# A change to a kernel

A Trainium2 kernel in Tile. Each change is traced through the code before it is run; then its result is given, and at the end why.

## The inputs

From the reference program:

~~~python
D_MODEL = 1024
BATCH = 1
SEQ = 256
DEPTH = 1
CHUNK = 64
Q_BLOCK = 128
HEAD_DIM = 64
D_MIX = D_MODEL
SB_HEADS = 8
SB_WIDTH = SB_HEADS * HEAD_DIM
RW_WIDTH = D_MIX - SB_WIDTH
RW_HEADS = RW_WIDTH // HEAD_DIM
DECAY_LORA = 64
AAA_LORA = 64
GATE_LORA = 128
RW_PROJ = 3 * RW_WIDTH + DECAY_LORA + AAA_LORA + GATE_LORA
PROJ_WIDTH = 3 * SB_WIDTH + RW_PROJ
D_FF = 2816
FFN_HALF = 0.5
RMS_EPS = 1e-6
LNX_EPS = 64e-5
GRID_W = 64
CTX_LEN = 256
EPS = 1e-6
N_HEADS = 8
HEAD_DIM_2 = D_MODEL // 16
QK_W = N_HEADS * 2 * HEAD_DIM_2
V_W = N_HEADS * 2 * HEAD_DIM_2
ATTN_SCALE = HEAD_DIM_2 ** -0.5
ROT_FREQS = HEAD_DIM_2 // 4
ROPE_BASE = 10000.0
LAMBDA_STD = 0.1
F_GROUPS = 4
F_GROUP_DIM = D_MODEL // 8
F_W = F_GROUPS * F_GROUP_DIM
Q_OFF = 0
K_OFF = Q_OFF + QK_W
V_OFF = K_OFF + QK_W
F_OFF = V_OFF + V_W
GA_OFF = F_OFF + F_W
GF_OFF = GA_OFF + D_MODEL
PROJ_W = GF_OFF + D_MODEL
N_GROUPS = 4
EXPERTS_PER_GROUP = 4
N_EXPERTS = N_GROUPS * EXPERTS_PER_GROUP
def setup_inputs(seed=0):
    out = dict(first_inputs(seed))
    for name, value in second_inputs(seed + 1).items():
        if name != "x":
            out[name + "_2"] = value
    return out
def setup_inputs(seed=0):
    import zlib
    import numpy as np
    out = dict(_drawn_inputs(seed))
    spreads = {}
    factors = {'sb_q_norm': 3.624,
     'sb_k_norm': 3.914,
     'rw_w2': 5.597,
     'rw_a0': 3.681,
     'rw_k_k': 4.615,
     'rw_k_a': 3.308,
     'rw_ln_w': 3.91,
     'rw_ln_b': 8.0,
     'norm_ffn2': 3.319,
     'b_mod_2': 3.524,
     'norm1_g_2': 8.0,
     'norm2_g_2': 6.545,
     'lam_q1_2': 64.0,
     'lam_k1_2': 64.0,
     'lam_q2_2': 5.192,
     'lam_k2_2': 4.702,
     'subln_g_2': 8.0,
     'b_router_group_2': 8.0,
     'b_router_expert_2': 8.0,
     'final_g_2': 8.106}
    for name, (base, spread) in spreads.items():
        noise = np.random.default_rng([zlib.crc32(name.encode()), seed]).standard_normal(out[name].shape)
        drawn = base * np.exp(spread * noise) if base else spread * noise
        out[name] = __import__('jax').numpy.asarray(drawn.astype(out[name].dtype))
    for name, factor in factors.items():
        out[name] = (out[name] * factor).astype(out[name].dtype)
    return out
~~~

## The kernel

This version passes the check below. Parts that the changes do not touch are left out, as marked.

~~~python
import itertools
import math
from contextlib import ExitStack
import numpy as np
import concourse.bass as bass
import concourse.tile as tile
from concourse import mybir
F32 = mybir.dt.float32
F32R = mybir.dt.float32r
I32 = mybir.dt.int32
AF = mybir.ActivationFunctionType
OP = mybir.AluOpType
AX = mybir.AxisListType
PSUM = bass.MemoryType.PSUM
T, D, FF = 256, 1024, 2816
EPS = 1e-6
KAP = math.exp(-0.5)
BIG = 1024.0
LAM_INIT = 0.8 - 0.6 * math.exp(0.0)
VEC = {}
_n = 0
for _k, _w in (("n1", 8), ("nm", 8), ("n2", 8), ("g1n", 8), ("g2n", 8), ("sbq", 1), ("sbk", 1),
# ... lines 23 to 26 left out
NV = _n
# ... lines 28 to 74 left out
CFG = dict(
# ... lines 76 to 79 left out
    hp=100, hot={"r": 100, "c": 50, "w": 100, "a": 50},
# ... lines 81 to 85 left out
    raw=4, hi=3, fp=1, f0=(1, 0), mi=13, ri=5, hn=(9, 11),
# ... lines 87 to 89 left out
    moe={"4": 4, "xe": 2, "oh": 2, "h": 3, "1": 2, "m": 16}, raws=(5, 4, 4))
class Stop(Exception):
    pass
def body(tc, I, out, dbg=None, stop=None, R=None):
    nc = tc.nc
    es = ExitStack()
    with es:
        try:
            _body(tc, nc, es, I, out, dbg or {}, stop, dict(CFG, **(R or {})))
        except Stop:
            pass
def _body(tc, nc, es, I, out, dbg, stop, R):
    pool = lambda name, bufs, **k: es.enter_context(tc.tile_pool(name=name, bufs=bufs, **k))
# ... lines 103 to 107 left out
    split = hs.enter_context(tc.tile_pool(name="split", bufs=1, reuse_waits="tile"))
    ph = ExitStack()
    es.enter_context(ph)
    PE, ACT, DVE, POOL = nc.tensor, nc.scalar, nc.vector, nc.gpsimd
    P = {"s": "", "tag": {"a": "s", "b": "s", "p": "r", "g": "r"}, "ps": 0, "n": 0, "n2": 0, "busy": False}
    gens, prio = {}, {}
    def phase(name):
        ph.close()
        P["pool"] = ph.enter_context(tc.tile_pool(name=name, bufs=1, reuse_waits="tile"))
        P["psum"] = ph.enter_context(tc.tile_pool(name="ps" + name, bufs=1, space=PSUM, reuse_waits="tile"))
        P["pairs"] = name == "mid"
        P["b"] = R[name]
        return P["pool"]
    def a4(name, dt=F32):
        return P["att"].tile([128, 1024], dt, name=name, tag="a4", bufs=R["att"]["4"])
    def a2(name, dt=F32):
        return P["att"].tile([128, 512], dt, name=name, tag="a2", bufs=R["att"]["2"])
    def alloc(kind, w, name, dt, tag=None):
        if kind == "2" and P.get("ffn2"):
            return a2(name, dt)
        t = (P["tag"].get(P["s"], P["s"]) if tag is None else tag) + kind
        if t not in P["b"]:
            t = kind
        return P["pool"].tile([128, w], dt, name=name, tag="k" + t, bufs=P["b"][t])
    def t4(name, dt=F32, tag=None):
        return alloc("4", 1024, name, dt, tag)
    def t2(name, dt=F32, tag=None):
        return alloc("2", 512, name, dt, tag)
    def t1(name, dt=F32, tag=None):
        return alloc("1", 256, name, dt, tag)
    def sm(name, w=16):
        assert w <= 32
        return alloc("m", 32, name, F32, None)[:, :w]
    def pa(name):
        t = pp.tile([128, 512], F32, name=name, tag="A", bufs=4)
        return t
    def pc(name, t):
        t = P["psum"].tile([128, 1024], F32, name=name, tag=t, bufs=1)
        return t
    def grab(keep=0):
        while len(P["free"]) <= keep:
            yield True
        return P["free"].pop()
    def pc2(name, t=None):
        if t is None:
            P["n2"] += 1
            t = "CD"[P["n2"] % 2]
        if P["pairs"]:
            t = pc(name, t)
            return [t[:, 0:512], t[:, 512:1024]]
        return [P["psum"].tile([128, 512], F32, name=name, tag=f"{t}{n}", bufs=1) for n in range(2)]
    def start(key, g, off=None):
        gens[key], prio[key] = g, None if off is None else tc.cur_priority + off
    def step(key, n=None):
        s0, p0 = P["s"], tc.cur_priority
        P["s"] = key
        if prio[key] is not None:
            tc.cur_priority = prio[key]
        run(gens[key], n)
        P["s"] = s0
        if prio[key] is not None:
            prio[key] = tc.cur_priority
            tc.cur_priority = p0
    def f32(ap):
        return ap.bitcast(F32)
    def dump(name, ap):
        if name in dbg:
            nc.gpsimd.dma_start(dbg[name], ap)
    def tables(name):
        tc.keep_in_program_order(ACT.preload_act_table_set(name + "_and_others"))
    def mark(name):
        if stop == name:
            raise Stop()
    mm = PE.matmul
    def mm3(o, l, r, first, last):
        mm(o, l[0], r[0], start=first, stop=False)
        mm(o, l[0], r[1], start=False, stop=False)
        mm(o, l[1], r[0], start=False, stop=last)
    nraw = [0]
    def raw_tile():
        return st.tile([128, 2048], F32, name="raw", tag="raw", bufs=R["raw"])
    def load_rows(src, k):
        n, i = R["raws"], nraw[0] % sum(R["raws"])
        if i < n[0]:
            raw = P["raw1"].tile([128, 2048], F32, name="rawa", tag="rawa", bufs=n[0])
        elif i < n[0] + n[1]:
            raw = raw_tile()
        else:
            raw = P["raw2"].tile([128, 2048], F32, name="rawb", tag="rawb", bufs=n[2])
        nraw[0] += 1
        nc.sync.dma_start(raw, src.rearrange("(p k) n -> p (k n)", k=k))
        return raw
    def load(src, nk, n, parts=1):
        raw = raw_tile()
        rv, sv = raw[:, :nk * n].rearrange("p (k n) -> p k n", k=nk), src.rearrange("(k p) n -> p k n", p=128)
        m = nk // parts
        for i in range(parts):
            nc.sync.dma_start(rv[:, m * i:m * i + m], sv[:, m * i:m * i + m])
        return raw
    def split_w(raw, i, sub=None, later=False):
        hi, lo = (split.tile([128, 1024], F32R, name=n, tag=n, bufs=R["hi"]) for n in ("hi", "lo"))
        r = raw[:, 1024 * i:1024 * i + 1024]
        with tc.high_priority(R["hp"] if P["ps"] else 1):
            ACT.activation(hi, r, AF.Copy)
            low = lambda: (sub or DVE).tensor_tensor(lo, r, f32(hi), op=OP.subtract)
            if not later:
                low()
        return hi, lo, low
    def picker(hl_, n):
        per = 1024 // n
        def w(k):
            s_ = slice(n * (k % per), n * (k % per) + n)
            return hl_[k // per][0][:, s_], hl_[k // per][1][:, s_]
        return w
    def chunk(src, nk, n):
        raw = load(src, nk, n)
        return picker([split_w(raw, i) for i in range(nk * n // 1024)], n)
    def cols(w, c0, n, k0=0, nk=8):
        return chunk(w[k0 * 128:(k0 + nk) * 128, c0:c0 + n], nk, n)
    def fm256(w, c0, h, l, nk=8, wk=None, ps=None):
        wk = wk() if wk else cols(w, c0, 256, 0, nk)
        ps = pa("pj") if ps is None else ps
        for f in range(2):
            for k in range(nk):
                wh, wl = wk(k)
                s_ = slice(128 * f, 128 * f + 128)
                mm3(ps[:, 256 * f:256 * f + 256], (wh[:, s_], wl[:, s_]), (h(k), l(k)), k == 0, k == nk - 1)
        return ps
# ... lines 236 to 240 left out
        ps = pa("pj")
# ... lines 242 to 250 left out
    def proj_tm_steps(w, c0, h, l, ps):
        for kh in range(2):
# ... lines 253 to 256 left out
            for k in range(4):
                K = 4 * kh + k
# ... lines 259 to 266 left out
    def wait(name):
        return -max(R["w"][name], 0.01)
    def follow(streams, order):
        late = []
        def advance(k):
            P["s"] = k
            p0, off = tc.cur_priority, R["hot"].get(k, 0)
            tc.cur_priority = p0 - off
            c = next(streams[k], None)
            tc.cur_priority += off
            return c is not True
        def retry():
            for k in dict.fromkeys(late):
                while k in late and advance(k):
                    late.remove(k)
# ... lines 282 to 298 left out
    def proj_tm(w, c0, h, l, ps, pre=None):
        for kh in range(2):
            wk = pre[kh]() if pre else cols(w, c0, 512, 4 * kh, 4)
            for k in range(4):
                K = 4 * kh + k
                wh, wl = wk(k)
                for b in range(2):
                    s = slice(128 * b, 128 * b + 128)
                    mm(ps[b], h(K)[:, s], wh, start=K == 0, stop=False)
                    mm(ps[b], h(K)[:, s], wl, start=False, stop=False)
                    mm(ps[b], l(K)[:, s], wh, start=False, stop=K == 7)
            yield
    def last3(wk, lh, ps, first, last):
        for b in range(len(ps)):
            for n in range(2):
                s_ = slice(512 * n, 512 * n + 512)
                for f in range(2):
                    wh, wl = wk(f)
                    mm3(ps[b][n], lh(f, b), (wh[:, s_], wl[:, s_]), first and f == 0, last and f == 1)
    def down256(w, j, lh, ps, first, last, by_block=False):
# ... lines 319 to 332 left out
    def yield_value(g):
        while True:
            try:
                next(g)
            except StopIteration as e:
                return e.value
    def run(g, n=None):
        k = 0
        while n is None or k < n:
            try:
                next(g)
            except StopIteration:
                return False
            k += 1
        return True
    c1 = cp.tile([128, CST1.shape[1]], F32, name="c1")
    vec = cp.tile([128, NV], F32, name="vec")
    C = lambda k: c1[:, OFF1[k][0]:OFF1[k][0] + OFF1[k][1]]
    V = lambda k, i=0, n=1: vec[:, VEC[k][0] + i:VEC[k][0] + i + n]
    x = []
    nc.sync.dma_start(vec, I["vecs"])
    for b in range(2):
        xb = cp.tile([128, D], F32, name=f"x{b}")
# ... lines 356 to 358 left out
    ones = cp.tile([128, 128], F32, name="ones")
    POOL.memset(ones, 1.0)
    ident = cp.tile([128, 128], F32, name="ident")
    POOL.affine_select(out=ident, in_=ones, pattern=[[1, 128]], compare_op=OP.is_equal, fill=0.0, base=0,
                       channel_multiplier=-1)
    H = [cp.tile([128, 1024], F32R, name=f"H{i}") for i in range(4)]
    K4 = [cp.tile([128, 1024], F32, name=f"K{i}") for i in range(4)]
    nhalf = cp.tile([128, 32], F32, name="nhalf")
    POOL.memset(nhalf, -0.5)
    nones = cp.tile([128, 128], F32, name="nones")
    POOL.memset(nones, -1.0)
    tt = DVE.tensor_tensor
    top, bot = slice(0, 64), slice(64, 128)
    halves = (top, bot)
    def rsqrt(o, ss, scale, eps, n):
        ms = sm("ms", n)
        DVE.tensor_scalar(ms, ss, scale, eps, op0=OP.mult, op1=OP.add)
        POOL.tensor_tensor(o, ms, nhalf[:, :n], op=OP.pow)
    def mean_square(o, xb, scratch):
        ss, ms = sm("ss", 2), sm("ms", 1)
        for n in range(2):
            s_ = slice(512 * n, 512 * n + 512)
            ACT.activation(scratch[:, s_], xb[:, s_], AF.Square, scale=1.0 / 32, accum_out=ss[:, n:n + 1])
        POOL.tensor_scalar(ms, ss[:, 0:1], EPS, ss[:, 1:2], op0=OP.add, op1=OP.add)
        POOL.tensor_tensor(o, ms, nhalf[:, :1], op=OP.pow)
    def normed(xs, name):
        res, rss = [], []
        for b in range(2):
            xn, rs = t4(name), sm("rs", 1)
            mean_square(rs, xs[b], xn)
            res.append(xn)
            rss.append(rs)
        for b in range(2):
            for n in range(2):
                s_ = slice(512 * n, 512 * n + 512)
                DVE.tensor_scalar(res[b][:, s_], xs[b][:, s_], rss[b], None, op0=OP.mult)
        return res
    def hl(name, tag=None):
        if tag == "H":
            h, l = H[0:2], H[2:4]
        else:
            h = [t4(name + "h", F32R, tag) for _ in range(2)]
            l = [t4(name + "l", F32R, tag) for _ in range(2)]
        v = lambda ts: (lambda k: ts[k // 4][:, 256 * (k % 4):256 * (k % 4) + 256])
        return v(h), v(l)
    def tslot(pss, k):
        return pss[(0, 2, 1, 3)[k % 4]][:, 256 * (k // 4):256 * (k // 4) + 256]
# ... lines 406 to 422 left out
    def split2(dh, dl, src):
        ACT.activation(dh, src, AF.Copy)
        tt(dl, src, f32(dh), op=OP.subtract)
# ... lines 426 to 429 left out
        part = lambda t, n: t[:, 512 * n:512 * n + 512]
        def square(b, n):
            ACT.activation(part(xn[b], n), part(xs[b], n), AF.Square, scale=1.0 / 32, accum_out=ss[b][:, n:n + 1])
        def rstd(b):
            ms = sm("ms", 1)
            POOL.tensor_scalar(ms, ss[b][:, 0:1], EPS, ss[b][:, 1:2], op0=OP.add, op1=OP.add)
            POOL.tensor_tensor(rs[b], ms, nhalf[:, :1], op=OP.pow)
        def scaled(b, n):
            DVE.tensor_scalar(part(xn[b], n), part(xs[b], n), rs[b], None, op0=OP.mult)
        def transposed(b):
            for k in range(8):
                PE.transpose(tslot(pss, k)[:, 128 * b:128 * b + 128], xn[b][:, 128 * k:128 * k + 128], ident)
        with tc.manual_schedule(engines={mybir.EngineType.Activation, mybir.EngineType.DVE, mybir.EngineType.Pool}):
# ... lines 443 to 464 left out
            def low(k):
                if bias is None:
                    DVE.scalar_tensor_tensor(l(k), tslot(pss, k), sc(k), f32(h(k)), op0=OP.mult, op1=OP.subtract)
                else:
                    tt(l(k), ts[k], f32(h(k)), op=OP.subtract)
# ... lines 470 to 486 left out
    def swiglu(xs, g, wg, wu, wd, pre=None):
# ... lines 488 to 495 left out
        acc = [pc2("acc") for _ in range(2)]
        nch = FF // 256
        pend = None
        def down(j, hT, order=False):
            s_ = lambda f, b: slice(256 * f + 128 * b, 256 * f + 128 * b + 128)
            down256(wd, j, lambda f, b: (hT[0][:, s_(f, b)], hT[1][:, s_(f, b)]), acc, j == 0, j == nch - 1, order)
# ... lines 502 to 517 left out
        def add(b, n):
            o = xs[b][:, 512 * n:512 * n + 512]
            DVE.scalar_tensor_tensor(o, acc[b][n], 0.5, o, op0=OP.mult, op1=OP.add)
        M["evac"] = add
        yield
    SC = cp.tile([128, 8, 32], F32, name="SC")
    def silu_c():
        POOL.memset(SC, 0.0)
        for r, nm in ((0, "c"), (1, "cc")):
            ACT.activation(SC[:, :, r], V(nm, 0, 8), AF.Silu)
    modF = cp.tile([128, 3, 4, 4, 2], F32, name="modF")
    sh2p, sc2p, n2p = (cp.tile([128, 8], F32, name=n) for n in ("sh2p", "sc2p", "n2p"))
# ... lines 530 to 534 left out
        tt(t, t, mrow[c], op=OP.add)
# ... lines 536 to 547 left out
    def mod_bcast(hl_, j):
        pg, q = pa("gbp"), slice(32 * j, 32 * j + 1)
        for n in range(2):
            mm(pg, onesr[q], hl_[n][q], start=n == 0, stop=n == 1, tile_position=(32 * j, 0))
        return pg
    w2i = I["w_in_2"]
    col = lambda t: (lambda k: t[:, k:k + 1])
    def modv(name, v, r, norm=None):
        t = cp.tile([128, 8], F32, name=name)
        src = modF[:, v // 2, :, 2 * (v % 2):2 * (v % 2) + 2, r].rearrange("p b j -> p j b")
        tv = t.rearrange("p (j b) -> p j b", j=2)
        if norm is None:
            DVE.tensor_copy(tv, src)
        else:
            DVE.tensor_scalar(tv, src, 1.0, None, op0=OP.add)
            tt(t, t, V(norm, 0, 8), op=OP.mult)
        mods[name] = t
    mod_src = lambda c, k: I["w_mod_2"][128 * k:128 * k + 128, 2048 * c:2048 * c + 2048]
    loaded, todo = {}, [(c, k) for c in range(3) for k in range(8)]
    def mod_load():
        c, k = todo.pop(0)
        loaded[c, k] = [(a4 if "att" in P else t4)("wm") for _ in range(2)]
        for n in range(2):
            nc.sync.dma_start(loaded[c, k][n], mod_src(c, k)[:, 1024 * n:1024 * n + 1024])
    def modulation():
        mrs = [cp.tile([128, 512], F32, name=f"modr{i}") for i in range(2)]
        for c in range(3):
            mr = mrs[c % 2]
            for kh in range(2):
                ps = pa("modp")
                for k in range(4 * kh, 4 * kh + 4):
                    wm = loaded.pop((c, k), None)
                    if wm is None:
                        todo.remove((c, k))
                        raw = st.tile([128, 2048], F32, name="raw", tag="raw", bufs=R["raw"])
# ... lines 583 to 640 left out
    def context_values(n):
        h, l = hl("", "H")
        ps = [pa("vcp") for _ in range(2)]
        yield from proj_tm_steps(w2i, 2048 + 512 * n, h, l, ps)
        for b in range(2):
            ACT.activation(K4[2 + b][:, 512 * n:512 * n + 512], ps[b], AF.Copy)
# ... lines 647 to 651 left out
    for i, _ in enumerate(swiglu(x, gain("n1"), I["ffn1_gate"], I["ffn1_up"], I["ffn1_down"], pre)):
        if i > 1 and i % 2 and len(loaded) < R["m1"]:
            mod_load()
    FIRST = (0, 256)
# ... lines 656 to 667 left out
    omu = cp.tile([128, 14], F32, name="omu")
    DVE.tensor_scalar(omu, V("mu", 0, 14), -1.0, 1.0, op0=OP.mult, op1=OP.add)
    def shift_mix(ps, xo, mu0):
        uom = [(ps[:, 256 * j:256 * j + 256], xo[:, 256 * j:256 * j + 256], mu0 + j) for j in range(2)]
        for u, o, m in uom:
            ACT.activation(o, u, AF.Copy, scale=omu[:, m:m + 1])
        for u, o, m in uom:
            DVE.scalar_tensor_tensor(o[:, 1:], u[:, 0:255], V("mu", m), o[:, 1:], op0=OP.mult, op1=OP.add)
    def done():
        M["h"] = M.get("h", 0) + 1
    def win256(c):
        return psq[c] if c in psq else (yield from fm256_steps(win, c, M["hT"], M["lT"]))
    def proj4(c0, mu0, name, xo=None):
        xo = xo or t4(name)
        for i in range(2):
            ps = yield from win256(c0 + 256 * i)
            shift_mix(ps, xo[:, 512 * i:512 * i + 512], mu0 + 2 * i)
        M[name] = xo
        done()
    def rwkv():
        hT, lT = M["hT"], M["lT"]
# ... lines 689 to 692 left out
        ps = yield from win256(3072)
# ... lines 694 to 731 left out
        DVE.tensor_tensor_scan(cs, E1, sw, 0.0, op0=OP.mult, op1=OP.add)
        tt(sw, cs, sw, op=OP.subtract)
# ... lines 734 to 739 left out
        tt(kk, kk, sq, op=OP.mult)
# ... lines 741 to 746 left out
        tt(kf, kf, xK, op=OP.mult)
        tt(av, kk, av, op=OP.mult)
# ... lines 749 to 759 left out
        LM = [[t4("LM") for _ in range(2)] for _ in range(2)]
# ... lines 761 to 781 left out
        A, TD = t1("A"), t1("TD")
# ... lines 783 to 789 left out
        Q = t2("Q")
# ... lines 791 to 798 left out
        X = t2("X")
# ... lines 800 to 806 left out
        def mm32(ps, l, r):
            for n in range(16):
                for g in range(4):
                    p_ = slice(32 * g, 32 * g + 32)
                    mm(ps[p_, 32 * n:32 * n + 32], l[p_, 32 * n:32 * n + 32], r[p_, 32 * n:32 * n + 32],
                       start=True, stop=True, tile_position=(32 * g, 32 * g))
        ps = pa("zp")
# ... lines 814 to 817 left out
        ps = pa("tp")
# ... lines 819 to 821 left out
        tt(T2, Tm, ps, op=OP.add)
        Tm = T2
        TT = t2("TT")
        DVE.transpose(TT, Tm)
        yield wait("t")
        TF = t4("TF")
        tf = TF.rearrange("p (n t) -> p n t", t=64)
        POOL.memset(TF, 0.0)
        Z = t2("Z")
# ... lines 831 to 854 left out
        XV = []
        for c in range(4):
# ... lines 857 to 863 left out
            X = t1("XV")
# ... lines 865 to 870 left out
        for c in range(4):
            X = XV[c]
# ... lines 873 to 892 left out
            if c < 3:
# ... lines 894 to 900 left out
                if c:
                    SP = t1("SP")
# ... lines 903 to 918 left out
            if c < 3:
                S = Sn
# ... lines 921 to 930 left out
    def side():
# ... lines 932 to 955 left out
        for i in range(2):
            B = t4("BKt")
# ... lines 958 to 1031 left out
        hT, lT = M["hT"], M["lT"]
# ... lines 1033 to 1072 left out
        def causal(t):
            for u in range(2):
                v = t[:, 384 * u:384 * u + 384].rearrange("p (n t) -> p n t", t=128)[:, 0:3:2, :]
                POOL.affine_select(out=v, in_=v, pattern=[[0, 2], [1, 128]], compare_op=OP.is_gt, fill=0.0, base=0,
                                   channel_multiplier=-1)
# ... lines 1078 to 1129 left out
    def rows_tm(w, h, l, ps, js=range(4)):
        for j in js:
            down256(w, j, lambda f, b: (h(2 * j + f)[:, 128 * b:128 * b + 128], l(2 * j + f)[:, 128 * b:128 * b + 128]),
                    ps, j == 0, j == 3, j == 3)
# ... lines 1134 to 1149 left out
        acc = M["acc"] = [None, None]
# ... lines 1151 to 1184 left out
    def mod_steps():
        yield wait("m0")
        for _ in range(R["nm"]):
            if next(gens["m"], True):
                break
            yield 0.95
            yield wait("m")
    with tc.manual_schedule(engines={mybir.EngineType.PE}):
# ... lines 1193 to 1196 left out
    acc = M["acc"]
    P["ps"] = 0
    for b in range(2):
        for n in range(2):
            o = x[b][:, 512 * n:512 * n + 512]
            tt(o, acc[b][n], o, op=OP.add)
        dump(f"x2_{b}", x[b])
    phase("blk")
    att = ExitStack()
    es.enter_context(att)
    P["att"] = att.enter_context(tc.tile_pool(name="att", bufs=1, side="right", reuse_waits="tile"))
    P["ffn2"] = True
    for i, _ in enumerate(swiglu(x, lambda k: V("n2", k), I["ffn2_gate"], I["ffn2_up"], I["ffn2_down"])):
        if i == 0:
            run(context_values(1))
        if i > 1 and i % 2 and todo:
            mod_load()
    P["ffn2"] = False
    sc1, sh1 = mods["sc1"], mods["sh1"]
    hT, lT, *w0 = lead(x, [w2i[512 * i:512 * i + 512, 1024:1536] for i in range(2)], 4, 512, col(sc1), col(sh1), M["evac"])
    M.clear()
    for b in range(2):
        dump(f"x3_{b}", x[b])
    run(gens["m"])
    lams = t1("lams")[0:1]
    nc.sync.dma_start(lams, I["lams"])
    l2 = sm("l2", 2)[0:1]
    lv = lams.rearrange("p (a b d) -> p a b d", a=2, b=2)
    lpp = t1("lpp")[0:1, 0:128].rearrange("p (a d) -> p a d", a=2)
    tt(lpp, lv[:, :, 0, :], lv[:, :, 1, :], op=OP.mult)
    DVE.tensor_reduce(l2, lpp, axis=AX.X, op=OP.add)
# ... lines 1228 to 1230 left out
    DVE.tensor_scalar(nl, nl, LAM_INIT, None, op0=OP.subtract)
    ps = pa("nlp")
    mm(ps[:, 0:1], ones[0:1, :], nl, start=True, stop=True)
    nlam = cp.tile([128, 1], F32, name="nlam")
    DVE.tensor_copy(nlam, ps[:, 0:1])
    cA, cB = t4("cA"), a2("cB")
    nc.sync.dma_start(cA, I["cst2"][:, 0:1024])
    nc.sync.dma_start(cB, I["cst2"][:, 1024:1536])
    C2 = lambda k: (cA if OFF2[k][0] < 1024 else cB)[:, OFF2[k][0] % 1024:OFF2[k][0] % 1024 + OFF2[k][1]]
    def rope(ps, b, o, scale):
        cosb = C2("cos")[:, 64 * b:64 * b + 64][:, None, :].to_broadcast([128, 8, 64])
        sv = C2("sin")[:, 64 * b:64 * b + 64].rearrange("p (a r f) -> p a r f", a=2, r=2)
        pv = ps.rearrange("p (h a r f) -> p h a r f", h=8, a=2, r=2)
        t = a2("ropet")
        tv = t.rearrange("p (h a r f) -> p h a r f", h=8, a=2, r=2)
        for r in range(2):
            tt(tv[:, :, :, r, :], pv[:, :, :, 1 - r, :], sv[:, :, r, :][:, None].to_broadcast([128, 8, 2, 16]), op=OP.mult)
        tt(o.rearrange("p (h d) -> p h d", h=8), ps.rearrange("p (h d) -> p h d", h=8), cosb, op=OP.mult)
        tt(o, o, t, op=OP.add)
    QT, KlT, Vl = [], [], []
    def qk_proj(c0, dst, scale, w0=None):
        pend = None
        def tr(ro):
            q = a4("qk2T")
            for jj in range(2):
                pt = pa("qkt")
                for j in range(2):
                    for b in range(2):
                        PE.transpose(pt[:, 256 * j + 128 * b:256 * j + 128 * b + 128],
                                     ro[b][:, 256 * jj + 128 * j:256 * jj + 128 * j + 128], ident)
                ACT.activation(q[:, 512 * jj:512 * jj + 512], pt, AF.Copy, scale=scale)
            dst.append(q)
        for n in range(2):
            ps = pc2("qkp")
            yield from proj_tm(w2i, c0 + 512 * n, hT, lT, ps, None if n else w0)
            ro = []
            for b in range(2):
                o = a2("ro")
                rope(ps[b], b, o, scale)
                ro.append(o)
            if pend:
                tr(pend)
# ... lines 1273 to 1275 left out
    def v_proj():
        Vl.extend([a4("Vl") for _ in range(2)])
        for n in range(2):
            ps = pc2("vlp")
            yield from proj_tm(w2i, 2048 + 512 * n, hT, lT, ps)
            for b in range(2):
                ACT.activation(Vl[b][:, 512 * n:512 * n + 512], ps[b], AF.Copy)
# ... lines 1283 to 1292 left out
    tl = lambda t, h: t[h // 4][:, 256 * (h % 4):256 * (h % 4) + 256]
    vsrc = lambda kb, h: (Vc[kb] if kb < 2 else Vl[kb - 2])[:, 128 * h:128 * h + 128]
    side_n = [0]
    def side_bank():
        side_n[0] += 1
        return P["psum"].tile([128, 512], F32, name="pj", tag=f"D{side_n[0] % 2}", bufs=1)
# ... lines 1299 to 1301 left out
    def attention():
        pav = {}
        def front(h, qb):
            p, ss = [], sm("sse", 2)
            sc = [pa("scp") for _ in range(2)]
            for n, kT in enumerate((KcT, KlT)):
                for ps, half in zip(sc, halves):
                    mm(ps[:, 256 * n:256 * n + 256], tl(QT, h)[half, 128 * qb:128 * qb + 128], tl(kT, h)[half],
                       start=True, stop=True)
            for i, ps in enumerate(sc):
                mx = sm("mx", 1)
                DVE.tensor_reduce(mx, ps, axis=AX.X, op=OP.max, negate=True)
                e = a2("pe")
                ACT.activation(e, ps, AF.Exp, bias=mx, accum_out=ss[:, i:i + 1])
                p.append(e)
            rc, cf = sm("rc", 2), sm("cf", 1)
            DVE.reciprocal(rc, ss)
# ... lines 1319 to 1321 left out
        def back(h, qb, a, rc):
            if h % 4 == 0:
                if qb == 0:
                    pav["t"] = pc2("pav", "C")
                pav[qb] = pav["t"][qb]
            pt = pa("aT")
            for kb in range(4):
                PE.transpose(pt[:, 128 * kb:128 * kb + 128], a[:, 128 * kb:128 * kb + 128], ident)
            aT = a2("aT")
            ACT.activation(aT, pt, AF.Copy)
# ... lines 1332 to 1337 left out
        def norm(n):
            for b in range(2):
                rs = sm("rs8", 4)
                rsqrt(rs, ss8[b][:, 4 * n:4 * n + 4], 1.0 / 128, EPS, 4)
                hv = heads[b][:, 512 * n:512 * n + 512].rearrange("p (h d) -> p h d", h=4)
                tt(hv, hv, rs[:, :, None].to_broadcast([128, 4, 128]), op=OP.mult)
        def turn(n):
            ps = [side_bank() for _ in range(2)]
            for b in range(2):
                for k in range(4):
                    o = 256 * (k // 2) + 128 * b
                    PE.transpose(ps[k % 2][:, o:o + 128], heads[b][:, 512 * n + 128 * k:512 * n + 128 * k + 128], ident)
            h_, l_ = t4("aTh", F32R), t4("aTl", F32R)
            for k in range(4):
                src, o = ps[k % 2][:, 256 * (k // 2):256 * (k // 2) + 256], slice(256 * k, 256 * k + 256)
                ACT.activation(h_[:, o], src, AF.Copy, scale=sub)
                DVE.scalar_tensor_tensor(l_[:, o], src, sub, f32(h_[:, o]), op0=OP.mult, op1=OP.subtract)
            aT_.append((h_, l_))
        prev = None
        for h in range(8):
# ... lines 1358 to 1378 left out
    def fourier():
        fT = t4("fT")
        for i in range(2):
            ACT.activation(fT[:, 512 * i:512 * i + 512], fm256(w2i, 3072 + 256 * i, hT, lT, ps=side_bank()), AF.Copy)
            yield
        AB = [t4("AB") for _ in range(2)]
        for b in range(2):
            for gg in range(2):
                ps = pa("fft")
                for g in range(2):
                    G = 2 * gg + g
# ... lines 1390 to 1393 left out
        for gg in range(2):
            ps = pa("fft2")
            for g in range(2):
                G = 2 * gg + g
# ... lines 1398 to 1406 left out
        for i in range(4):
            sg = t2("sg")
            ACT.activation(sg, fm256(w2i, 4608 + 256 * i, hT, lT, ps=side_bank()), AF.Tanh, scale=0.5)
            yield
            pF = fm256(I["w_four_out_2"], 256 * i, fo[0], fo[1], 4, ps=side_bank())
# ... lines 1412 to 1416 left out
    def gate_a(i):
        ACT.activation(sga[i // 2][:, 512 * (i % 2):512 * (i % 2) + 512],
                       fm256(w2i, 3584 + 256 * i, hT, lT, ps=side_bank()), AF.Tanh, scale=0.5)
    sc2, sh2 = mods["sc2"], mods["sh2"]
    wr, rbias = cp.tile([128, 8, 20], F32, name="wr"), cp.tile([128, 20], F32, name="rbias")
    ltr = cp.tile([128, 256], F32R, name="ltr")
    def router():
        nc.sync.dma_start(wr[:, :, 0:4], I["w_router_group_2"].rearrange("(k p) n -> p k n", p=128))
        nc.sync.dma_start(wr[:, :, 4:20], I["w_router_expert_2"].rearrange("(k p) n -> p k n", p=128))
        nc.sync.dma_start(rbias, rows("rb"))
        nc.sync.dma_start(n2p.rearrange("p (h j) -> p h j", h=2),
                          bass.AP(tensor=I["n2row"].tensor, offset=I["n2row"].offset, ap=[[4, 128], [512, 2], [1, 4]]))
        DVE.tensor_copy(ltr[:, 0:128], C("lt"))
# ... lines 1430 to 1432 left out
        tt(shw, wr, b8(sh2), op=OP.mult)
        DVE.tensor_reduce(shs, shw.rearrange("p k n -> p n k"), axis=AX.X, op=OP.add)
        tt(wr, wr, b8(sc2), op=OP.mult)
        ps = pa("rbp")
# ... lines 1437 to 1451 left out
    P["raw1"] = es.enter_context(tc.tile_pool(name="raw1", bufs=1, side="right", reuse_waits="tile"))
    g1b, g2b = K4[1], K4[3]
    part = lambda t, n: t[:, 512 * n:512 * n + 512]
    for n in range(2):
        ACT.activation(part(g1b, n), mod_bcast(mhl[0], n), AF.Copy)
        ACT.activation(part(g2b, n), mod_bcast(mhl[1], 2 + n), AF.Copy)
    aTh, aTl = (lambda k, n=n: aT_[k // 4][n][:, 256 * (k % 4):256 * (k % 4) + 256] for n in range(2))
    yh, yl = hl("y2", "H")
    for i in range(4):
        pA = fm256(I["w_attn_out_2"], 256 * i, aTh, aTl)
# ... lines 1462 to 1465 left out
        for f in range(2):
            k, yf = 2 * i + f, ya[:, 256 * f:256 * f + 256]
            ACT.activation(yh(k), yf, AF.Copy, scale=0.5)
            DVE.scalar_tensor_tensor(yl(k), yf, 0.5, f32(yh(k)), op0=OP.mult, op1=OP.subtract)
    acc = [pc2("acc") for _ in range(2)]
    rows_tm(I["w_out_2"], yh, yl, acc)
    L, rsx = cp.tile([128, 2, 20], F32, name="L"), cp.tile([128, 2], F32, name="rsx")
    xnh, xnl, xT = H[0:2], H[2:4], [t4("xT") for _ in range(2)]
    pl = pa("lgp")
    route = tc.manual_schedule(engines={mybir.EngineType.DVE, mybir.EngineType.Activation})
    route.__enter__()
    def x_add(b):
        ss, ms = sm("ss", 2), sm("ms", 1)
        for n in range(2):
            t, o = t2("mixt"), part(x[b], n)
            tt(t, acc[b][n], part(g1b, n), op=OP.mult)
            tt(o, o, t, op=OP.add)
            ACT.activation(t, o, AF.Square, scale=1.0 / 32, accum_out=ss[:, n:n + 1])
        POOL.tensor_scalar(ms, ss[:, 0:1], EPS, ss[:, 1:2], op0=OP.add, op1=OP.add)
        POOL.tensor_tensor(rsx[:, b:b + 1], ms, nhalf[:, :1], op=OP.pow)
        dump(f"x4_{b}", x[b])
    def x_turn(b):
        for kh in range(2):
            ps = pa("trp")
            for k in range(4):
                o = 512 * kh + 128 * k
                PE.transpose(ps[:, 128 * k:128 * k + 128], x[b][:, o:o + 128], ident)
            if b:
                DVE.tensor_copy(part(xT[b], kh), ps)
            else:
                ACT.activation(part(xT[b], kh), ps, AF.Copy)
    rows4 = lambda t: t.rearrange("p (h q j) -> p h j q", h=2, j=4)
    tiles4 = lambda t: t.rearrange("p (h j q) -> p h j q", h=2, j=4)
    def x_high(b):
        for h in range(2):
            ACT.activation(tiles4(xnh[b])[:, h], rows4(x[b])[:, h], AF.Copy, scale=rsx[:, b:b + 1])
    def x_low(b):
        for h in range(2):
            DVE.scalar_tensor_tensor(tiles4(xnl[b])[:, h], rows4(x[b])[:, h], rsx[:, b:b + 1], tiles4(f32(xnh[b]))[:, h],
                                     op0=OP.mult, op1=OP.subtract)
    def logits(b):
        for k in range(8):
            mm(pl[:, 32 * b:32 * b + 20], xT[b][:, 128 * k:128 * k + 128], wr[:, k, :], start=k == 0, stop=k == 7)
    rk, sel = cp.tile([128, 2, 5, 4], F32, name="rk"), cp.tile([128, 2, 4], F32, name="sel")
    m16 = cp.tile([128, 2, 16], F32R, name="m16")
# ... lines 1511 to 1517 left out
        tt(gt, vj, vi, op=OP.is_gt)
        tt(eq, vj, vi, op=OP.is_equal)
        tt(eq, eq, tri, op=OP.mult)
        tt(gt, gt, eq, op=OP.add)
# ... lines 1522 to 1538 left out
    P["raw2"] = hs.enter_context(tc.tile_pool(name="raw2", bufs=1, reuse_waits="tile"))
    mp = phase("moe")
    def s3(name, n=4):
        return sm(name, 2 * n).rearrange("p (b n) -> p b n", b=2)
# ... lines 1543 to 1545 left out
    big = lambda name, dt=F32: mp.tile([128, 2, 16], dt, name=name, tag=name, bufs=1)
# ... lines 1547 to 1549 left out
    mm(pr[:, 16:32], ltr[:, 0:128], m16[:, 1, :], start=False, stop=True)
    oh = [alloc("oh", 1024, "oh", F32R, "") for _ in range(2)]
    def one_hot(b, e0, n):
        tt(oh[b].rearrange("p (e s) -> p e s", e=16)[:, e0:e0 + n],
           C("iota")[:, None, 0:64].to_broadcast([128, n, 64]),
           pr[:, 16 * b + e0:16 * b + e0 + n, None].to_broadcast([128, n, 64]), op=OP.is_equal)
# ... lines 1556 to 1560 left out
    def fold(v, name, op, r=None):
        a, r = sm(name + "a", 4), sm(name + "f", 2) if r is None else r
        av = a.rearrange("p (b n) -> p b n", b=2)
        pt_(av, v[:, :, 0:2], v[:, :, 2:4], op=op)
        pt_(r[:, :, None], av[:, :, 0:1], av[:, :, 1:2], op=op)
        return r
    def chosen(v, name):
        a, r = big(name + "a"), s3(name)
        a = by4(a)
        pt_(a, v, g4(sel), op=OP.mult)
        pt_(a[:, :, 0:2], a[:, :, 0:2], a[:, :, 2:4], op=OP.add)
        pt_(r, a[:, :, 0], a[:, :, 1], op=OP.add)
        return r
    gl = L[:, :, 0:4]
    leg, rke = chosen(by4(L[:, :, 4:20]), "leg"), chosen(rk[:, :, 1:5], "rke")
    e1_, e2_ = s3("e1"), s3("e2")
    for i, e in enumerate((e1_, e2_)):
        POOL.tensor_scalar(e, rke, float(i), None, op0=OP.is_equal)
    ed, tg, td = sm("ed", 10), s3("tg"), s3("td")
# ... lines 1580 to 1597 left out
    ghl = mp.tile([128, 2, 2, 4], F32R, name="ghl", tag="ghl", bufs=1)
    POOL.tensor_copy(ghl[:, :, 0], gates)
    pt_(ghl[:, :, 1], gates, f32(ghl[:, :, 0]), op=OP.subtract)
    gov, ov, ovs = big("gov"), big("ov"), sm("ovs", 2)
    POOL.tensor_scalar(ov, pr16, 64.0 - BIG, None, op0=OP.is_ge)
    pt_(ov, ov, f32(m16), op=OP.mult)
    pt_(by4(gov), by4(ov), e4(gates), op=OP.mult)
    fg = K4[2]
    nc.gpsimd.dma_start(fg, bass.AP(tensor=I["final_g_2"].tensor, offset=I["final_g_2"].offset, ap=[[0, 128], [1, D]]))
    gsl = sm("gsl", 8)
    novi = mp.tile([1, 1], I32, name="novi", tag="novi", bufs=1)
    xe, hps, yaccs, hTs, backs = {}, {}, {}, {}, {}
    experts = (I["w_exp_gate_2"], I["w_exp_up_2"], I["w_exp_down_2"])
    def gather(p):
        t = alloc("xe", 2048, "xe", F32, "")
        for u in range(2):
            xe[p + u] = lambda k, u=u: t[:, 256 * k + 128 * u:256 * k + 128 * u + 128]
        for k in range(8):
            if k % 2 == 0:
                ps = pa("gat")
            o, s_ = ps[:, 256 * (k % 2):256 * (k % 2) + 256], slice(128 * k, 128 * k + 128)
            for i, w in enumerate((xnh, xnl)):
                for b in range(2):
                    mm(o, w[b][:, s_], oh[b][:, 128 * p:128 * p + 256], start=i + b == 0, stop=i + b == 2)
            DVE.tensor_scalar(t[:, 256 * k:256 * k + 256], o, sc2p[:, k:k + 1], sh2p[:, k:k + 1], op0=OP.mult, op1=OP.add)
            if p == 0 and k in (1, 3):
                one_hot(k // 2, 4, 12)
    def places():
        ps = pa("gsl")
# ... lines 1627 to 1630 left out
        v = ps[:, 0:32].rearrange("p (q h i) -> p q h i", h=2, i=2)
        for u, s_ in enumerate(halves):
            DVE.tensor_copy(gsl[s_], v[s_, :, 0, u])
            tt(gsl[s_], gsl[s_], v[s_, :, 1, u], op=OP.add)
        DVE.tensor_reduce(ovs, ov, axis=AX.X, op=OP.add)
        po = pa("ovp")
        for b in range(2):
            mm(po[0:1, 0:1], ovs[:, b:b + 1], ones[:, 0:1], start=b == 0, stop=b == 1)
        DVE.tensor_copy(novi, po[0:1, 0:1])
    def back(p):
        t = backs[p] = t1("back", F32R)
        ps = pa("oht")
        for b in range(2):
            PE.transpose(ps[:, 128 * b:128 * b + 128], f32(oh[b][:, 128 * p:128 * p + 128]), ident)
        DVE.tensor_copy(t, ps[:, 0:256])
    def pair_mm(o, l, r, first, last):
        for u in range(2):
            mm(o[halves[u]], l[:, 64 * u:64 * u + 64], r[u], start=first, stop=last, tile_position=(0, 64 * u))
    def product(p, w, ps):
        for h in range(2):
            raw = [load_rows(w[2 * p + u][512 * h:512 * h + 512], 4) for u in range(2)]
            for j in range(4):
                k = 4 * h + j
                pair_mm(ps, xe[p](k), [r[:, 512 * j:512 * j + 512] for r in raw], k == 0, k == 7)
    def gate(p):
        ps = pa("pg")
        product(p, experts[0], ps)
        hps[p] = alloc("h", 512, "hp", F32, "")
        ACT.activation(hps[p], ps, AF.Silu)
    def up(p):
        ps = pa("pu")
        product(p, experts[1], ps)
        DVE.scalar_tensor_tensor(hps[p], ps, gsl[:, p:p + 1], hps[p], op0=OP.mult, op1=OP.mult)
    def hidden_T(hp, t):
        ps = pa("eT")
        for f in range(4):
            o = 256 * (f // 2) + f % 2
            PE.transpose(ps[:, 128 * f:128 * f + 128], hp[:, o:256 * (f // 2) + 256:2], ident)
        ACT.activation(t, ps, AF.Copy)
        return t
    def down(p):
        yaccs[p] = pc2("yacc")
        raws = []
        for j in range(2):
            raws.append([load_rows(experts[2][2 * p + u][256 * j:256 * j + 256], 2) for u in range(2)])
        steps = [(f, n) for f in range(4) for n in range(2)]
        if p == 7:
            steps.sort(key=lambda v: v[1])
        for f, n in steps:
            o = 1024 * (f % 2) + 512 * n
            pair_mm(yaccs[p][n], hTs[p][:, 128 * f:128 * f + 128], [r[:, o:o + 512] for r in raws[f // 2]], f == 0, f == 3)
    def scatter(p):
        yf, yh_, yl_ = t4("yf"), t4("yh", F32R), t4("yl", F32R)
        for n in range(2):
            tt(part(yf, n), yaccs[p][n], part(g2b, n), op=OP.mult)
            ACT.activation(part(yh_, n), part(yf, n), AF.Copy)
            tt(part(yl_, n), part(yf, n), f32(part(yh_, n)), op=OP.subtract)
        def add():
            for n in range(2):
                for b in range(2):
                    r, ps = backs[p][:, 128 * b:128 * b + 128], pa("scat")
                    mm(ps, r, part(yh_, n), start=True, stop=False)
                    mm(ps, r, part(yl_, n), start=False, stop=True)
                    tt(part(x[b], n), part(x[b], n), ps, op=OP.add)
        return add
    def overflow():
        nov = nc.values_load(novi, min_val=0, max_val=512)
        with tc.If(nov > 0):
            xo = []
            for b in range(2):
                t, xT = t4("yf"), t4("yh")
                tt(t, f32(xnh[b]), f32(xnl[b]), op=OP.add)
                for k in range(8):
                    ps = pa("gat")
                    PE.transpose(ps[:, 0:128], t[:, 128 * k:128 * k + 128], ident)
                    DVE.tensor_scalar(xT[:, 128 * k:128 * k + 128], ps[:, 0:128], sc2p[:, k:k + 1], sh2p[:, k:k + 1],
                                      op0=OP.mult, op1=OP.add)
                xo.append(xT)
            acc = [pc2("yacc") for _ in range(2)]
            for e in range(16):
                hp, hT = t4("hp"), t4("hT")
                hp, hT = ([part(t, b) for b in range(2)] for t in (hp, hT))
                for w in range(2):
                    ps = [pa("pg") for _ in range(2)]
                    for h in range(2):
                        raw = load_rows(experts[w][e][512 * h:512 * h + 512], 4)
                        for j in range(4):
                            k = 4 * h + j
                            for b in range(2):
                                mm(ps[b], xo[b][:, 128 * k:128 * k + 128], raw[:, 512 * j:512 * j + 512], start=k == 0,
                                   stop=k == 7)
                    for b in range(2):
                        if w:
                            DVE.scalar_tensor_tensor(hp[b], ps[b], gov[:, b, e:e + 1], hp[b], op0=OP.mult, op1=OP.mult)
                        else:
                            ACT.activation(hp[b], ps[b], AF.Silu)
                for b in range(2):
                    hidden_T(hp[b], hT[b])
                for j in range(2):
                    raw = load_rows(experts[2][e][256 * j:256 * j + 256], 2)
                    for i in range(2):
                        f = 2 * j + i
                        for b in range(2):
                            for n in range(2):
                                o = 1024 * i + 512 * n
                                mm(acc[b][n], hT[b][:, 128 * f:128 * f + 128], raw[:, o:o + 512], start=e == 0 and f == 0,
                                   stop=e == 15 and f == 3)
            for b in range(2):
                t = t4("yf")
                for n in range(2):
                    tt(part(t, n), acc[b][n], part(g2b, n), op=OP.mult)
                    tt(part(x[b], n), part(x[b], n), part(t, n), op=OP.add)
    gather(0)
    route.__exit__(None, None, None)
    with tc.manual_schedule(engines={mybir.EngineType.PE}):
        add = None
        for p in range(8):
            gate(p)
            if p:
                down(p - 1)
                add = scatter(p - 1)
            else:
                places()
            up(p)
            if p % 2 and p < 7:
                gather(p + 1)
            back(p)
            if add:
                add()
            hTs[p] = hidden_T(hps[p], alloc("h", 512, "hT", F32, ""))
            if p == 6:
                overflow()
        down(7)
        scatter(7)()
    xn, sq = [t4("xn") for _ in range(2)], t4("sq")
    rs, ss = [sm("rs", 1) for _ in range(2)], [sm("ss", 2) for _ in range(2)]
    for n in range(2):
        for b in range(2):
            ACT.activation(part(sq, n), part(x[b], n), AF.Square, scale=1.0 / 32, accum_out=ss[b][:, n:n + 1])
            if not (b and n):
                tt(part(xn[b], n), part(x[b], n), part(fg, n), op=OP.mult)
    for b in range(2):
        ms = sm("ms", 1)
        POOL.tensor_scalar(ms, ss[b][:, 0:1], EPS, ss[b][:, 1:2], op0=OP.add, op1=OP.add)
        POOL.tensor_tensor(rs[b], ms, nhalf[:, :1], op=OP.pow)
    for b in range(2):
        for n in range(2):
            o = part(xn[b], n)
            if b and n:
                DVE.scalar_tensor_tensor(o, part(x[b], n), rs[b], part(fg, n), op0=OP.mult, op1=OP.mult)
            elif n:
                DVE.tensor_scalar(o, o, rs[b], None, op0=OP.mult)
            else:
                ACT.activation(o, o, AF.Copy, scale=rs[b])
            (nc.sync if n else nc.scalar).dma_start(out[0, 128 * b:128 * b + 128, 512 * n:512 * n + 512], o)
def arrays_of(inputs):
    a = {k: np.ascontiguousarray(np.asarray(v)) for k, v in inputs.items()}
# ... lines 1788 to 1809 left out
def kernel(**inputs):
# ... lines 1811 to 1815 left out
    for name, a in arrays_of(inputs).items():
        arrays[f"in_{name}_dram"] = a
        args[name] = nc.dram_tensor(f"in_{name}_dram", a.shape, mybir.dt.from_np(a.dtype), kind="ExternalInput").ap()
    out = nc.dram_tensor("out_0_dram", (1, T, D), F32, kind="ExternalOutput").ap()
    with _tile.TileContext(nc) as tc:
        body(tc, args, out)
    r = _run(nc, [arrays], core_ids=[0])
    return r.results[0]["out_0_dram"]
~~~

## The check

Each version is built for the chip and then run in the instruction-level simulator with its race detector on. The run must end, and the outputs must be finite and agree with the reference within bounds. A version can fail by a data race, a semaphore race, a deadlock, NaN or inf, wrong values, a read of memory that it has not written, or a refusal by the build. The simulator fills memory that was never written with NaN and refuses most reads of bytes that still belong to an earlier tile. Tile gives a tile its slot at its first write; tiles of one tag take their slots in the order in which the code first writes them, while other ready work may be reordered; a deadlock over slots is found when the kernel is built. The race detector takes semaphore waits and drains, with what follows from them, as order. Queue order serves between TensorE's matmuls and transposes, except in the row-tile case below; on another engine it does not order a compute instruction's write after an earlier compute instruction's read, whatever the distance. It also counts as data races, when nothing orders them, two engines on one PSUM bank and 32-partition quadrant, reads included; two matmuls from different row tiles of one tiling mode into one bank and quadrant; and two Pool instructions in which different Q7 cores both read or both write the same 16 partitions, the cores being counted from each operand's start partition. A wait on an engine's compute instruction covers its earlier compute instructions. Most reads of SBUF or PSUM bytes last written under another tensor's name are refused, padding included.

## Change 1, to the kernel above

~~~diff
--- before.py
+++ after.py
@@ -1646,20 +1646,24 @@
     def pair_mm(o, l, r, first, last):
         for u in range(2):
             mm(o[halves[u]], l[:, 64 * u:64 * u + 64], r[u], start=first, stop=last, tile_position=(0, 64 * u))
-    def product(p, w, ps):
-        for h in range(2):
-            raw = [load_rows(w[2 * p + u][512 * h:512 * h + 512], 4) for u in range(2)]
+    ahead = {}
+    def fetch(p, i):
+        n = 512 if i < 2 else 256
+        return [[load_rows(experts[i][2 * p + u][n * h:n * h + n], n // 128) for u in range(2)] for h in range(2)]
+    def product(p, i, ps):
+        raws = ahead.pop((p, i), None) or fetch(p, i)
+        for h, raw in enumerate(raws):
             for j in range(4):
                 k = 4 * h + j
                 pair_mm(ps, xe[p](k), [r[:, 512 * j:512 * j + 512] for r in raw], k == 0, k == 7)
     def gate(p):
         ps = pa("pg")
-        product(p, experts[0], ps)
+        product(p, 0, ps)
         hps[p] = alloc("h", 512, "hp", F32, "")
         ACT.activation(hps[p], ps, AF.Silu)
     def up(p):
         ps = pa("pu")
-        product(p, experts[1], ps)
+        product(p, 1, ps)
         DVE.scalar_tensor_tensor(hps[p], ps, gsl[:, p:p + 1], hps[p], op0=OP.mult, op1=OP.mult)
     def hidden_T(hp, t):
         ps = pa("eT")
@@ -1670,9 +1674,7 @@
         return t
     def down(p):
         yaccs[p] = pc2("yacc")
-        raws = []
-        for j in range(2):
-            raws.append([load_rows(experts[2][2 * p + u][256 * j:256 * j + 256], 2) for u in range(2)])
+        raws = ahead.pop((p, 2), None) or fetch(p, 2)
         steps = [(f, n) for f in range(4) for n in range(2)]
         if p == 7:
             steps.sort(key=lambda v: v[1])
@@ -1694,9 +1696,12 @@
                     tt(part(x[b], n), part(x[b], n), ps, op=OP.add)
         return add
     def overflow():
+        def some(w, k, i, n):
+            t = t4("few")
+            nc.sync.dma_start(t.rearrange("p (k n) -> p k n", k=n), w.rearrange("(p k) n -> p k n", k=k)[:, i:i + n])
+            return t
         nov = nc.values_load(novi, min_val=0, max_val=512)
         with tc.If(nov > 0):
-            xo = []
             for b in range(2):
                 t, xT = t4("yf"), t4("yh")
                 tt(t, f32(xnh[b]), f32(xnl[b]), op=OP.add)
@@ -1705,40 +1710,27 @@
                     PE.transpose(ps[:, 0:128], t[:, 128 * k:128 * k + 128], ident)
                     DVE.tensor_scalar(xT[:, 128 * k:128 * k + 128], ps[:, 0:128], sc2p[:, k:k + 1], sh2p[:, k:k + 1],
                                       op0=OP.mult, op1=OP.add)
-                xo.append(xT)
-            acc = [pc2("yacc") for _ in range(2)]
-            for e in range(16):
-                hp, hT = t4("hp"), t4("hT")
-                hp, hT = ([part(t, b) for b in range(2)] for t in (hp, hT))
-                for w in range(2):
-                    ps = [pa("pg") for _ in range(2)]
-                    for h in range(2):
-                        raw = load_rows(experts[w][e][512 * h:512 * h + 512], 4)
-                        for j in range(4):
-                            k = 4 * h + j
-                            for b in range(2):
-                                mm(ps[b], xo[b][:, 128 * k:128 * k + 128], raw[:, 512 * j:512 * j + 512], start=k == 0,
-                                   stop=k == 7)
-                    for b in range(2):
-                        if w:
-                            DVE.scalar_tensor_tensor(hp[b], ps[b], gov[:, b, e:e + 1], hp[b], op0=OP.mult, op1=OP.mult)
+                acc = pc2("yacc")
+                for e in range(16):
+                    hp = alloc("h", 512, "hp", F32, "")
+                    for i in range(2):
+                        ps = pa("pg")
+                        for k in range(8):
+                            if k % 2 == 0:
+                                raw = some(experts[i][e][512 * (k // 4):512 * (k // 4) + 512], 4, k % 4, 2)
+                            mm(ps, xT[:, 128 * k:128 * k + 128], part(raw, k % 2), start=k == 0, stop=k == 7)
+                        if i:
+                            DVE.scalar_tensor_tensor(hp, ps, gov[:, b, e:e + 1], hp, op0=OP.mult, op1=OP.mult)
                         else:
-                            ACT.activation(hp[b], ps[b], AF.Silu)
-                for b in range(2):
-                    hidden_T(hp[b], hT[b])
-                for j in range(2):
-                    raw = load_rows(experts[2][e][256 * j:256 * j + 256], 2)
-                    for i in range(2):
-                        f = 2 * j + i
-                        for b in range(2):
-                            for n in range(2):
-                                o = 1024 * i + 512 * n
-                                mm(acc[b][n], hT[b][:, 128 * f:128 * f + 128], raw[:, o:o + 512], start=e == 0 and f == 0,
-                                   stop=e == 15 and f == 3)
-            for b in range(2):
+                            ACT.activation(hp, ps, AF.Silu)
+                    hT = hidden_T(hp, alloc("h", 512, "hT", F32, ""))
+                    for f in range(4):
+                        raw = some(experts[2][e][256 * (f // 2):256 * (f // 2) + 256], 2, f % 2, 1)
+                        for n in range(2):
+                            mm(acc[n], hT[:, 128 * f:128 * f + 128], part(raw, n), start=e + f == 0, stop=e == 15 and f == 3)
                 t = t4("yf")
                 for n in range(2):
-                    tt(part(t, n), acc[b][n], part(g2b, n), op=OP.mult)
+                    tt(part(t, n), acc[n], part(g2b, n), op=OP.mult)
                     tt(part(x[b], n), part(x[b], n), part(t, n), op=OP.add)
     gather(0)
     route.__exit__(None, None, None)
@@ -1759,6 +1751,7 @@
                 add()
             hTs[p] = hidden_T(hps[p], alloc("h", 512, "hT", F32, ""))
             if p == 6:
+                ahead.update({k: fetch(*k) for k in ((7, 0), (6, 2), (7, 1))})
                 overflow()
         down(7)
         scatter(7)()
~~~

### Trace

1. The diff in order.
 - `pair_mm` is untouched. `ahead` and `fetch(p, i)` are new: four `load_rows` calls, indexed [h][u], on tags rawa/raw/rawb.
 - `product` takes an expert index and pops `ahead` or fetches. `gate` passes 0 and `up` passes 1.
 - `down` pops `(p, 2)` or fetches.
 - `overflow` gains `some`, a sync DMA into `t4("few")` (tag k4, 128x1024 F32). Its body now handles one block `b` at a time, with `hp` and `hT` on tag kh and one `pc2` accumulator per block.
 - At p == 6, before `overflow()`, `ahead` receives (7,0), (6,2), (7,1): 12 raw tiles.

2. Does `fetch` load the same rows as before? For i < 2, n = 512 and `n // 128` = 4, so the source is `w[2p+u][512h:512h+512]` with k=4, as before. For i = 2, n = 256 and k = 2, giving rows 256h to 256h+255, as before with j in place of h. `down` indexes `raws[f // 2]` and then lists over u, which matches [h][u]. In `product`, `for h, raw in enumerate(raws)` gives the two u tiles, and slice `512 * j` is unchanged. The values are the same.

3. Without `ahead`, all four loads of a product now precede its first matmul in the code. For p = 0: four tiles for gate, four for up. For p = 3: gate 4, down(2) 4, up 4. The order of first writes among raw tiles is unchanged, and four is far below 5+4+4 = 13 slots. Each load needs only tiles whose matmuls come earlier in the PE order.

4. Can the 12 prefetched tiles jam the slots? `load_rows` picks its pool by `nraw % 13`, with 5, 4 and 4 indices for the three tags. Any 12 consecutive counts hit 12 distinct residues, so at most 5 rawa, 4 raw and 4 rawb are asked for. Tiles older than those belong to up(5) and earlier calls, gate(6), down(5) and up(6), all of whose matmuls are coded before the prefetch. After the block, gate(7) pops (7,0), down(6) pops (6,2), up(7) pops (7,1), and down(7) fetches four more. The first of those takes the thirteenth residue and the next three take those of (7,0), whose matmuls are already ahead in PE order. No wait points forward. The old overflow also advanced `nraw` by 16·6 = 96; dropping that only shifts the residue.

5. Do the prefetched tiles survive the conditional block? They are first written outside `tc.If`, and nothing inside it calls `load_rows` any more. So the block neither takes a raw slot nor reads one, whichever way the branch goes. The readers after the block are ordinary tile reads, for which Tile puts in the DMA waits.

6. Tag k4 inside `overflow`, four slots (`"4": 4`). The key in `P["s"]` cannot matter: the moe dictionary holds only "4", "xe", "oh", "h", "1", "m", so a prefixed key falls back to "4" and an empty prefix gives "4". On entry, the yf, yh and yl of `scatter(5)` have had their last reads coded, those of yh and yl in `add()`, called at p = 6 before `overflow`. In block b = 0, `t` takes one slot, `xT` another, and the `few` tiles use the rest.
 Question: if slots were handed out strictly round-robin, would a `few` tile land on `xT`'s slot and wait for ever? The old code kept two `xT` tiles live through 16 rounds of `hp`/`hT` in the same four slots; under strict rotation its sixth tile would already have needed the first `xT`'s slot. It built, so slots are taken as they become free. Here `xT` holds one and at least two serve `few`, three once `t` is read.

7. The `few` stream by trips. e = 0, i = 0: k = 0, 2, 4, 6 load four tiles, each read by two matmuls and then freed. The PE order is program order under `manual_schedule`, so load m+3 waits only for matmuls of an earlier tile. The down part loads four tiles, one per f. Middle e = 8 is the same. Last e = 15: 12 tiles, then `t = t4("yf")`, which needs one slot; the earlier ones are released. For b = 1, `t` and the new `xT` follow that yf: three at most with the old `xT` gone after the up product of e = 15. No cycle appears.

8. Layout of `some`. For gate and up, `w.rearrange("(p k) n -> p k n", k=4)` on 512x512 gives [128, 4, 512]; `[:, i:i+2]` with i = `k % 4` = 0 or 2 gives [128, 2, 512], matching the tile view with k=2, n=512. At k = 5, h = 1, the tile loaded at k = 4 holds j = 0, 1, and `part(raw, 1)` is j = 1, equal to the old `512 * j` slice. For down, 256x1024 becomes [128, 2, 1024]; `[:, f%2:f%2+1]` gives [128, 1, 1024], matching k=1. The old offset `1024*i + 512*n` becomes `part(raw, n)` of that tile. All 1024 columns are written before any read, and the DMA is a plain F32 copy from the sync queue, which needs no cast.

9. Tag kh, three slots (`"h": 3`). At the call, `hTs[6]` is held until down(6). `hps[6]` has been read by `hidden_T`, and `hTs[5]` was read by down(5). Two slots remain. For e = 0: `hp` takes one (Silu), `hT` the other. For e = 1: `hp` takes the slot freed after the transposes of e = 0, and `hT` waits for the eight down matmuls of e = 0, which precede it in PE order. For e = 15 the same. The suspicion of a shortage fails, since the pair needs exactly two.

10. PSUM. `pc2` with `pairs` False gives C0/C1 or D0/D1. Two calls still occur in `overflow`, so the alternation for down(6) is as before. `yaccs[5]` was read by `scatter(5)` earlier. `acc[0]` and `acc[1]` are separate tiles and thus separate banks, so each has one group: `start=e + f == 0` fires once per n, and stop at e = 15, f = 3. The Trainium skill states that a start flag clears bits over the whole bank and quadrants, and the gate, up and transpose writes go to tag A banks, so the running sums keep their bits. `pa` tiles per round are gate, up and eT, each evacuated by ACT or DVE, within four.

11. Values across the split. Block 0 updates `x[0]` before block 1 builds its `xT`, but `xT` comes from `xnh`/`xnl`, not from `x`. `gov[:, b, e:e+1]`, `g2b`, `sc2p` and `sh2p` are only read. Per block, the sums run over the same 16 experts in the same order. `hidden_T(hp, ...)` returns its tile, and `hp` is a 512-wide tile as its slices require.

12. Operand rules: matmul operands stay F32 in SBUF, PSUM reads are by DVE and ACT with one PSUM input each, and no new Pool instruction appears. No pool's width or buffer count grows, so space is unchanged.

13. Weighing: no fault was found. The riskiest new access is the `few` traffic beside the long-lived `xT` and the `hTs[6]` slot; `"4": 4`, `"h": 3` and the program order on PE close it. Left-out lines such as the setup of the pool `st` do not bear on this. A pass is forecast, with residual doubt about how the builder treats the long-held prefetched tiles around the conditional.

Verdict before the run: it passes the check (chance of passing: 83 in 100).

### Result

The version deadlocked.

~~~text
DeadlockException: Deadlock detected!
Tile hp_10030 (needed by I-10000, BassTileConditionalBlock from kernel.py::1704) is waiting for a slot of tag 'kh' of pool 'moe' (bufs=3); only 1 of that tag's slots is held (by hT_9955), but this control-flow block can't start until as many are free as its body uses.
Tile rawa_12085 (needed by I-12086, InstDMACopy from kernel.py::198) is waiting for a slot of tag 'rawa' (without tag= or offset=, a tile's tag is its name) of pool 'raw1' (bufs=5); all of that tag's slots are held by rawa_12083, rawa_9962, rawa_9964, rawa_9966, rawa_9984.
If the tiles on a line above must be live at the same time, raise bufs= for their tag or give some of them another tag.
  line 1813, in kernel: with _tile.TileContext(nc) as tc:
~~~

## Trying a fix

The message says the conditional block cannot start: hp_10030 needs tag kh (bufs=3), hT_9955 holds one slot, and the body needs more than the two left. hT_9955 is hTs[6], written before `overflow()` and read by down(6) after it, so it cannot be released first. The trace counted two live tiles, but the body's successive hp and hT tiles occupy all three slots. The changed lines `hp = alloc("h", ...)` and `hidden_T(hp, alloc("h", ...))` set this off; the old body used k4. The rawa line follows: by the load count, rawa_9962, 9964 and 9966 are prefetched for gate(7), 9984 for up(7), and rawa_12083 and 12085 are down(7)'s; gate(7) stands behind the block. Here the body can draw on tags that nothing holds across it. Tag k4 is such a tag, and one 1024-wide tile there carries both halves, leaving the prefetch untouched.

~~~diff
--- before.py
+++ after.py
@@ -1713,5 +1713,6 @@
                 acc = pc2("yacc")
                 for e in range(16):
-                    hp = alloc("h", 512, "hp", F32, "")
+                    hh = t4("hh")
+                    hp = part(hh, 0)
                     for i in range(2):
                         ps = pa("pg")
@@ -1724,5 +1725,5 @@
                         else:
                             ACT.activation(hp, ps, AF.Silu)
-                    hT = hidden_T(hp, alloc("h", 512, "hT", F32, ""))
+                    hT = hidden_T(hp, part(hh, 1))
                     for f in range(4):
                         raw = some(experts[2][e][256 * (f // 2):256 * (f // 2) + 256], 2, f % 2, 1)
~~~

The body no longer touches kh, so hTs[6] cannot hold it back, and gate(7) can then free the rawa slots. In k4 all four slots are free at entry. Inside, xT and hh hold two and two serve the few tiles; each next hh is written after the gate matmuls have released theirs. The new risk is this tighter k4 stream, or another tag that the block reserves. The static order shows no cycle, so a pass is likely. Chance of passing: 86 in 100.

The patched version passed the check.

The run confirms that freeing the block from kh removes both waits; the patched version was not run on a chip. It cures the fault and keeps the prefetch. Hidden tiles now share k4 with the `few` stream, leaving that stream fewer slots. That the body of change 1 took three kh slots is inferred from the refusal. The load count behind the rawa owners assumes no `load_rows` call in the left-out lines.

## Why change 1 failed

A conditional block is placed as one unit, so as many slots of a tag as its body uses and its tiles do not already hold must be free at entry, and here, with PE in program order under `manual_schedule`, no matmul coded after the block can release one first. The refusal with two kh slots free bears this out. Before the change, the body took `hp` and `hT` from `t4` and its raw tiles from tags with no tile live across the block, so nothing outside held it back.

On a chip. The build stops while the instructions are being ordered, so no program exists and nothing reaches a chip.

The trace in hindsight. Step 9 went wrong: "The suspicion of a shortage fails, since the pair needs exactly two." It had the right tag, three slots and `hTs[6]` held until `down(6)`, but admitted the block's tiles one at a time, as in straight-line code. It also took the two tiles live at once as the body's demand. The message asks for as many free slots as the body uses, and its 64 `hp` and `hT` tiles were refused with two free.

Steps 4 and 5 hold: the rawa wait of `down(7)` points back to `gate(7)`, and the block takes no raw slot. That wait is never met only because `gate(7)` stands behind a block that cannot start. Step 13's "no fault was found" rests on step 9, and its claim that `"h": 3` and the program order on PE close the risk is false for the same reason.

To carry over. When a change alters which tags the body of a `tc.If` uses, or which tiles are held across it, compare for each tag the slots that the body uses, less those its own tiles already hold, with those free at entry. A tile written before the block whose last reader must stay behind it, as by program order under `manual_schedule`, leaves one slot of its tag fewer.
